# A change to a kernel

A Trainium2 kernel in raw Bass. Each change is traced through the code before it is run; then its result is given, and at the end why.

## The inputs

From the reference program:

~~~python
D_MODEL = 1024
BATCH = 1
SEQ = 256
DEPTH = 2
N_A = DEPTH // 2
N_B = DEPTH - N_A
D_FF = 2816
LRU_WIDTH = D_MODEL
LRU_BLOCKS = 4
LRU_BW = LRU_WIDTH // LRU_BLOCKS
CONV_W = 4
LRU_C = 8.0
N_HEADS = 16
HEAD_DIM = 64
D_ATTN = N_HEADS * HEAD_DIM
Q_BLOCK = 128
EPS = 1e-6
GRID_W = 64
CTX_LEN = 256
FOUR_GROUPS = 4
FOUR_GC = D_MODEL // 8
FOUR_WIDTH = FOUR_GROUPS * FOUR_GC
NA_HEADS = 8
NA_HEAD_DIM = D_MODEL // 16
NA_WIDTH = NA_HEADS * NA_HEAD_DIM
NA_WIN_ROWS = 8
NA_WIN_COLS = 16
POOL_SIZES = (2, 4, 8, 16)
POOL_GC = D_MODEL // len(POOL_SIZES)
MLP_HIDDEN = 4 * D_MODEL
N_MOD = 6
RMS_EPS = 1e-6
N_EVEN = (DEPTH + 1) // 2
N_ODD = DEPTH // 2
_drawn_inputs = setup_inputs
def setup_inputs(seed=0):
    out = dict(first_inputs(seed))
    for name, value in second_inputs(seed + 1).items():
        if name != "x":
            out[name + "_2"] = value
    return out
def setup_inputs(seed=0):
    import zlib
    import numpy as np
    out = dict(_drawn_inputs(seed))
    spreads = {}
    factors = {'ffn1_norm': 8.0,
     'mix_norm': 4.568,
     'a_b_r': 8.0,
     'a_b_i': 8.0,
     'kv_norm': 5.112,
     'k_norm': 8.0,
     'q_norm': 8.0,
     'ffn2_norm': 8.0,
     'norm1_g_2': 7.466,
     'norm2_g_2': 14.7,
     'q_norm_g_2': 24.853,
     'k_norm_g_2': 8.0,
     'rpb_2': 64.0,
     'pool_scale_2': 28.168}
    for name, (base, spread) in spreads.items():
        noise = np.random.default_rng([zlib.crc32(name.encode()), seed]).standard_normal(out[name].shape)
        drawn = base * np.exp(spread * noise) if base else spread * noise
        out[name] = __import__('jax').numpy.asarray(drawn.astype(out[name].dtype))
    for name, factor in factors.items():
        out[name] = (out[name] * factor).astype(out[name].dtype)
    return out
~~~

## The kernel

This version passes the check below. Parts that the changes do not touch are left out, as marked.

~~~python
from contextlib import ExitStack
import numpy as np
from concourse import bass, mybir
F32 = mybir.dt.float32
F32R = mybir.dt.float32r
ALU = mybir.AluOpType
ACT = mybir.ActivationFunctionType
AX_X = mybir.AxisListType.X
P = 128
D = 1024
T = 256
NC = D // P
# ... lines 13 to 15 left out
MLS = MLP // P // 2
CONV = 4
HD = 64
EPS = 1e-6
NMOD = 6
BIG = -1e30
UNIT = 1024
RING = 8
AHEAD = 6
# ... lines 25 to 31 left out
AT = {}
_n = 0
for _name, _count in PHASES:
    AT[_name] = _n
    _n += _count
UNITS = _n
# ... lines 38 to 45 left out
MOD_COLS = [[4, 5, 0, 1, 6, 7], [8, 9, 2, 3, 10, 11], [0, 1, 2, 3, 4, 5], [6, 7, 8, 9, 10, 11]]
CTX_GROUPS = [2, 3]
# ... lines 48 to 53 left out
for _c, (_g, _q) in MOD_UNIT.items():
# ... lines 55 to 67 left out
CC = {"ident": 0, "ones": 128, "tri": 256, "headsum": 384, "stick": 512, "colmask": 896, "headbc": 960}
NCONST = CC["headbc"] + NC * P
NLATE = 1024 + 2 * P
STICK = T + P
TABW = 4 * 6 * HD
TY = {n: NC * i for i, n in enumerate(["cond", "cond2", "negabs", "e", "den", "q", "q2", "poly", "sp8", "nsp8", "relu",
# ... lines 74 to 89 stand in the diff
        self.params_in = sem("params_in")
        self.consts_in = sem("consts_in")
        self.mixer_consts_in = sem("mixer_consts_in")
        self.x_in = sem("x_in")
# ... lines 94 to 100 left out
        self.operand_hi = sem("operand_hi")
        self.operand_ready = sem("operand_ready")
        self.acc_ready = sem("acc_ready")
        self.acc_read = sem("acc_read")
# ... lines 105 to 107 left out
        self.ms_psum = sem("ms_psum")
        self.ms_ready = sem("ms_ready")
        self.root_ready = sem("root_ready")
# ... lines 111 to 125 left out
        self.dve_chain = sem("dve_chain")
# ... lines 127 to 141 left out
        self.head_sq = sem("head_sq")
        self.head_sum = sem("head_sum")
        self.head_ms = sem("head_ms")
        self.head_root = sem("head_root")
        self.head_rs = sem("head_rs")
        self.head_bc = sem("head_bc")
        self.normed = sem("normed")
# ... lines 149 to 151 left out
        self.z_masked = sem("z_masked")
# ... lines 153 to 156 left out
        self.cum_ready = sem("cum_ready")
        self.w_arg = sem("w_arg")
        self.w_ready = sem("w_ready")
        self.o_ready = sem("o_ready")
        self.ctx_full = sem("ctx_full")
        self.ctx_hi = sem("ctx_hi")
        self.ctx_lo = sem("ctx_lo")
# ... lines 164 to 190 left out
def build(nc, stream, x_in, ctx_in, small, consts, late, poolmat, tab, out):
    with ExitStack() as es:
# ... lines 193 to 198 left out
        u_hi_t = sb("u_hi", NC * 2 * T, F32R)
        u_lo_t = sb("u_lo", NC * 2 * T, F32R)
        hid_hi_t = sb("hid_hi", 2 * 512, F32R)
        hid_lo_t = sb("hid_lo", 2 * 512, F32R)
        rstd = sb("rstd", T)
        nrm = sb("nrm", 1024)
# ... lines 205 to 208 left out
        buf = [sb(f"buf{n}", 2048) for n in range(5)]
        buf5 = sb("buf5", NC * (T + CONV - 1))
        psum = es.enter_context(nc.psum_tensor("psum", [P, 8, 512], F32))
        x = x_t[:, :].rearrange("p (k t) -> p k t", k=NC)
        u_hi = u_hi_t[:, :].rearrange("p (k t) -> p k t", k=NC)
        u_lo = u_lo_t[:, :].rearrange("p (k t) -> p k t", k=NC)
        u_hif = u_hi_t[:, :].bitcast(F32).rearrange("p (k t) -> p k t", k=NC)
# ... lines 216 to 220 left out
        t2, sil, h32 = buf5[:, 0:512], buf5[:, 512:768], buf5[:, 768:1280]
        mod_acc = [buf[0][:, 0:512], buf[0][:, 512:1024]]
        ctx_acc = [buf[0][:, 1024:1536], buf[0][:, 1536:2048]]
        ms, root_t = nrm[:, 0:512], nrm[:, 512:1024]
# ... lines 225 to 231 stand in the diff
        headsum = cst[:, CC["headsum"]:CC["headsum"] + P].rearrange("p (k h) -> p k h", k=NC)
        headbc = cst[0:16, CC["headbc"]:CC["headbc"] + NC * P].rearrange("p (k n) -> p k n", k=NC)
        stick = cst[:, CC["stick"]:CC["stick"] + STICK]
        colmask = cst[:, CC["colmask"]:CC["colmask"] + HD]
        def ck(t, k=NC):
            return t[:, :].rearrange("p (k t) -> p k t", k=k)
        def col(name, k=0, n=1):
            return prm[:, COL[name] + k:COL[name] + k + n]
        def ty(name, k=0, n=1):
            return tiny[:, TY[name] + k:TY[name] + k + n]
        def part(l, n, k=None, c=0):
            if k is None:
                return mod[:, l, NC * n:NC * (n + 1), c]
            return mod[:, l, NC * n + k, c:c + 1]
        def half(b):
            return slice(b * 512, (b + 1) * 512)
        def bank2(b):
            return psum[:, b, :].rearrange("p (k t) -> p k t", k=2)
        def over2(row):
            return row.unsqueeze(1).broadcast_to([P, 2, T])
        def sem(name):
            return es.enter_context(nc.semaphore(name))
        S = Signals(sem)
# ... lines 255 to 305 left out
        def _(act):
            sc = nc.scalar
            nxt = [0]
            def split_hi(c):
# ... lines 310 to 317 left out
                sc.activation(w_hi[:, u], raw[:, u], ACT.Copy).then_inc(S.hi_ready, 1)
            def pump_to(last):
                while nxt[0] <= min(last, UNITS - 1):
                    split_hi(nxt[0])
                    nxt[0] += 1
            def x_updated(name, b):
# ... lines 324 to 326 left out
                else:
                    act.wait_ge(S.acc_read, 4 * RD[name] + b + 1)
            def square(n, src, b):
# ... lines 330 to 337 stand in the diff
                    x_updated(name, b)
                    for k in (2 * b, 2 * b + 1):
                        sc.activation(u_hi[:, k, 0:T], x[:, k, :], ACT.Identity, scale=col(gain, k))\
                          .then_inc(S.operand_hi, 1)
# ... lines 342 to 355 stand in the diff
                    sc.activation(u_hi[:, k, 0:T], ck(buf[3])[:, k, :], ACT.Identity, bias=shift(k))\
                      .then_inc(S.operand_hi, 1)
            def swiglu(name):
                c0, h0 = AT[name], STEPS[name]
                def hidden(j):
                    act.wait_ge(S.up_scaled, h0 + j + 1)
                    sc.activation(sil, t2[:, 0:T], ACT.Silu).then_inc(S.gated, 1)
                    act.wait_ge(S.hid_f32, h0 + j + 1)
                    sc.activation(hid_hi[:, j % 2, 0:T], h32[:, 0:T], ACT.Copy).then_inc(S.hid_hi_ready, 1)
                pump_to(c0 + ff_at("down", 0) - 1)
# ... lines 366 to 374 stand in the diff
            def mlp_operand(name, gain, b):
                x_updated(name, b)
                for k in (2 * b, 2 * b + 1):
                    sc.activation(u_hi[:, k, 0:T], x[:, k, :], ACT.Identity, scale=ty(gain, k)).then_inc(S.operand_hi, 1)
                square(NRM[name], x_t, b)
            def sqrelu(name):
                c0, h0 = AT[name], STEPS[name]
                assert nxt[0] == c0 + AHEAD + 2
                last = min(c0 + 4 * MLS - 2 + AHEAD, UNITS)
# ... lines 384 to 394 left out
            def head_norm(name, t, pieces, w):
                for b in range(pieces):
                    act.wait_ge(S.acc_read, 4 * RD["fq2" if name == "q2" else name] + b + 1 + (2 if name == "q2" else 0))
                    sc.activation(buf[4][:, half(b)], t[:, half(b)], ACT.Square).then_inc(S.head_sq, 1)
            def head_root(name, w):
                act.wait_ge(S.head_ms, HN[name] + 1)
                sc.activation(root_t[0:16, 0:w], ms[0:16, 0:w], ACT.Sqrt).then_inc(S.head_root, 1)
            act.wait_ge(S.params_in, 16)
            sc.activation(ty("cond", n=16), col("cond", n=16), ACT.Silu).then_inc(S.cond_silu, 1)
            act.wait_ge(S.lam_abs, 1)
            sc.activation(ty("e", n=NC), ty("negabs", n=NC), ACT.Exp).then_inc(S.lam_exp, 1)
            pump_to(1)
            for b in range(4):
                x_updated("start", b)
                for k in (2 * b, 2 * b + 1):
                    sc.activation(u_hi[:, k, 0:T], x[:, k, :], ACT.Identity, scale=col("ffn1_0", k))\
                      .then_inc(S.operand_hi, 1)
                square(0, x_t, b)
# ... lines 413 to 419 stand in the diff
            xc = ck(buf[0])
            for b in range(4):
                act.wait_ge(S.acc_read, 4 * RD["rec"] + b + 1)
# ... lines 423 to 482 left out
            act.wait_ge(S.acc_ready, 4 * ACC["v"] + 4)
            gain_operand("ffn1_1", "ffn1", norm=False)
            act.wait_ge(S.ctx_in, 16)
            act.wait_ge(S.head_sum, HN["k"] + 1)
            for b in range(4):
                square(NRM["ctx"], buf[3], b)
            pump_to(AT["ffn2"] + 3)
            act.wait_ge(S.ms_ready, NRM["ctx"] + 1)
            sc.activation(root_t[:, T:2 * T], ms[:, T:2 * T], ACT.Sqrt).then_inc(S.root_ready, 1)
# ... lines 492 to 511 stand in the diff
                act.wait_ge(S.e_ready, g + 1)
# ... lines 513 to 529 stand in the diff
            norm_only("ffn3", early=AT["k2"] + AHEAD)
            normed_operand(0, lambda k: part(0, 0, k))
            pump_to(AT["v2"] + 2)
            act.wait_ge(S.ms_psum, NRM["ffn3"] + 1)
# ... lines 534 to 536 left out
            act.wait_ge(S.head_sum, HN["q2"] + 1)
# ... lines 538 to 568 left out
            def na_turn(n):
# ... lines 570 to 573 left out
                dst = pt[h % 2].rearrange("p (k q) -> p k q", k=4)[:, :, qt * P:(qt + 1) * P]
# ... lines 575 to 588 left out
            na_hi(3)
            pump_to(AT["mlp0"] + AHEAD - 1)
            shift_operand(0)
# ... lines 592 to 598 stand in the diff
            v = ck(buf[3])
            for step in range(7):
                if step < 4:
                    for k in (2 * step, 2 * step + 1):
                        act.wait_ge(S.pool_norm, k + 1)
                        sc.activation(v[:, k, :], v[:, k, :], ACT.Identity, bias=part(1, 0, k)).then_inc(S.pool_u, 1)
                if 1 <= step < 5:
                    g = step - 1
                    act.wait_ge(S.pool_turned, g + 1)
                    sc.activation(buf[1][:, half(g)], psum[:, 4 + g, :], ACT.Copy).then_inc(S.pool_tok, 1)
                if 2 <= step < 6:
                    g = step - 2
                    act.wait_ge(S.pooled, g + 1)
                    sc.activation(u_hi[:, 2 * g:2 * g + 2, 0:T], bank2(4 + g), ACT.Copy).then_inc(S.pooled_hi, 1)
                if step >= 3:
# ... lines 614 to 620 stand in the diff
                act.dma_start(out[:, half(b)], x_t[:, half(b)]).then_inc(S.out_done, 16)
        @block.vector
        def _(dve):
# ... lines 624 to 626 left out
            def link(ins):
                chain[0] += 1
                ins.then_inc(S.dve_chain, 1)
                dve.wait_ge(S.dve_chain, chain[0])
# ... lines 631 to 646 left out
            def modulate(c, g, q):
# ... lines 648 to 655 left out
                ctx = f < 2 and idx in CTX_GROUPS
# ... lines 657 to 663 left out
                first = macs[0]
# ... lines 665 to 673 left out
            def pump_to(last):
                while nxt[0] <= min(last, UNITS - 1):
                    split_lo(nxt[0])
                    nxt[0] += 1
            def acc_ready(name, b):
                dve.wait_ge(S.acc_ready, 4 * ACC[name] + b + 1)
            def inverse_root(m, r, y):
                link(ve.reciprocal(y, r))
                link(ve.scalar_tensor_tensor(r, y, -0.5, m, ALU.mult, ALU.mult))
                link(ve.tensor_tensor(r, r, y, ALU.mult))
                return ve.scalar_tensor_tensor(y, r, 1.5, y, ALU.add, ALU.mult)
            def rms(name):
                n = NRM[name]
# ... lines 687 to 693 stand in the diff
                    acc_ready(name, b)
                    if coef is None or isinstance(coef, float):
                        ins = ve.scalar_tensor_tensor(x_t[:, half(b)], psum[:, b, :], coef or 1.0, x_t[:, half(b)],
# ... lines 697 to 701 left out
                    ins.then_inc(S.acc_read, 1)
# ... lines 703 to 739 left out
            def swiglu(name):
# ... lines 741 to 751 left out
                pump_to(c0 + ff_at("down", 0) - 1)
                for j in range(FFS - 2):
                    hidden(j)
# ... lines 755 to 764 stand in the diff
                dve.wait_ge(S.mod_summed, g + 1)
                ve.tensor_tensor(mod[:, l, at:at + 4, 0], psum[:, 6, 0:8].rearrange("p (m t) -> p m t", t=2)[:, :, 0],
                                 prm[:, COL["bmod"] + 48 * l + at:COL["bmod"] + 48 * l + at + 4], ALU.add)\
                  .then_inc(S.mod_read, 1)
            def read_context_modulation(f):
                dve.wait_ge(S.ctx_summed, f + 1)
                for n, idx in enumerate(CTX_GROUPS):
                    at = 4 * MOD_COLS[f][idx]
# ... lines 773 to 782 left out
            def sqrelu(name):
                c0, h0 = AT[name], STEPS[name]
                assert nxt[0] == c0 + AHEAD + 2
                last = min(c0 + 4 * MLS - 2 + AHEAD, UNITS)
# ... lines 787 to 799 left out
            def head_norm(name, t, chunks, w, gain, b0, between=lambda: None):
                n = HN[name]
                dve.wait_ge(S.head_sum, n + 1)
                ve.tensor_scalar(ms[0:16, 0:w], psum[0:16, HEAD_BANK[name], 0:w], 1.0 / HD, EPS, ALU.mult, ALU.add)\
                  .then_inc(S.head_ms, 1)
                dve.wait_ge(S.head_root, n + 1)
                inverse_root(ms[0:16, 0:w], root_t[0:16, 0:w], head_rs[0:16, 0:w]).then_inc(S.head_rs, 1)
                between()
                for b in range(chunks * w // 512):
                    dve.wait_ge(S.head_bc, HNP[name] + b + 1)
                    ve.scalar_tensor_tensor(t[:, half(b)], t[:, half(b)], col(gain), psum[:, b0 + b, :],
                                            ALU.mult, ALU.mult).then_inc(S.normed, 1)
# ... lines 812 to 830 left out
            e, den, q, q2, poly = (ty(n, n=NC) for n in ("e", "den", "q", "q2", "poly"))
# ... lines 832 to 931 left out
            for b in range(4):
                acc_ready("k", b)
                ve.tensor_tensor(ck(buf[1])[:, 2 * b:2 * b + 2, :], bank2(b), over2(rstd[:, :]), ALU.mult)\
                  .then_inc(S.acc_read, 1)
            head_norm("k", buf[1], NC, T, "kg", 0)
            pump_to(AT["ffn2"] + AHEAD - 1)
            for b in range(4):
                acc_ready("v", b)
                ve.tensor_tensor(ck(buf[0])[:, 2 * b:2 * b + 2, :], bank2(4 + b), over2(rstd[:, :]), ALU.mult)\
                  .then_inc(S.acc_read, 1)
            gain_operand_lo("ffn2", "ffn1_1")
            for b in range(4):
                dve.wait_ge(S.v_turned, b + 1)
                ve.tensor_copy(buf[2][:, half(b)], psum[:, b, :]).then_inc(S.v_out, 1)
# ... lines 946 to 976 stand in the diff
                dve.wait_ge(S.z_ready, g + 1)
                if g >= 4:
# ... lines 979 to 1008 stand in the diff
            rms("wo")
            swiglu("ffn3")
            update_x("ffn3", 0.5)
# ... lines 1012 to 1027 left out
            q2 = buf[0][:, 1024:2048]
# ... lines 1029 to 1048 left out
            def na_scores(n):
# ... lines 1050 to 1056 left out
                at = (h % 4) * 6 * HD + (2 - 2 * qt) * HD
# ... lines 1058 to 1119 left out
        def _(pe):
            te = nc.tensor
            def unit_ready(c, i=0):
                pe.wait_ge(S.lo_ready, RING * i + c + 1)
            def operand(name, k):
                pe.wait_ge(S.operand_ready, NC * OPS[name] + k + 1)
            def read(name, b):
                pe.wait_ge(S.acc_read, 4 * RD[name] + b + 1)
            def norm_sum(name):
                n = NRM[name]
                if name in PE_SUMS:
                    for k in range(NC):
                        pe.wait_ge(S.sq_ready, 4 * n + k // 2 + 1)
                        ins = te.matmul(psum[:, NORM_BANK.get(name, 7), 0:T], ones, buf[4][:, k * T:(k + 1) * T], start=k == 0,
                                        stop=k == NC - 1)
                    ins.then_inc(S.ms_psum, 1)
                    return
                pe.wait_ge(S.ssq_ready, POOL_SUMS[name] + 1)
# ... lines 1138 to 1147 stand in the diff
                return te.matmul(dst, w_lo[:, w], hi, start=False, stop=last, skip_group_check=True)
            begun = [-1]
            def all_k(c, i, dst, op=None, w=T):
                unit_ready(c, i)
                for k in range(NC):
                    if op:
# ... lines 1154 to 1159 stand in the diff
                    if free and n % 2 == 0:
                        free(n // 2)
                    ins = product(bank2(b0 + n // 2)[:, n % 2, :], c, n * P, hi, lo, first and n % 2 == 0, last)
                    if last and n % 2:
                        ins.then_inc(S.acc_ready, 1)
            def project(name, op, b0, free=None, hooks={}, first=0, end=NC, unit0=None):
                for k in range(first, end):
                    operand(op, k)
                    one_k((AT[name] if unit0 is None else unit0) + k - first, 0, u_hi[:, k, 0:T], u_lo[:, k, 0:T], b0, k == 0, k == NC - 1,
                          free if k == 0 else None)
                    if k in hooks:
                        hooks[k]()
# ... lines 1172 to 1228 left out
            def sqrelu(name, norm):
# ... lines 1230 to 1241 left out
                pe.wait_ge(S.shift_lo, 1 if name == "mlp0" else 2)
                up_pair(c0, 0, 0, 0, name, between=lambda: norm_sum(norm))
                pe.wait_ge(S.ms_ready, NRM[norm] + 1)
                up_pair(c0 + 2, 0, 1, 1)
                down(0, 0, c0 + 4, first=True)
                with pe.Fori(0, (MLS - 2) // 2) as i:
                    for s in range(2):
                        j, c = 2 + 2 * i + s, c0 + 6 + 4 * s
# ... lines 1250 to 1273 stand in the diff
            swiglu("ffn0", "start")
            project("rec", "mix0", 0, lambda b: read("ffn0", b), hooks={1: lambda: norm_sum("ffn0")})
            pe.wait_ge(S.ms_ready, NRM["ffn0"] + 1)
# ... lines 1277 to 1300 left out
            pe.wait_ge(S.ms_ready, NRM["ffn1"] + 1)
# ... lines 1302 to 1304 left out
            for b in range(4):
                pe.wait_ge(S.normed, HNP["k"] + b + 1)
                for m in range(4):
                    chunk = 4 * (b % 2) + m
                    read("v", chunk // 2)
                    ins = te.transpose(psum[:, b, m * P:(m + 1) * P], v_raw[:, chunk, (b // 2) * P:(b // 2 + 1) * P],
# ... lines 1311 to 1367 stand in the diff
                if n == 0:
                    unit_ready(AT["k2"] + 3)
                if n == 2:
                    pe.wait_ge(S.mod_read, 4 * MODG)
                for k in range(NC):
                    at = ((AT["k2"] + k // 2) % RING) * UNIT + ((k % 2) * 4 + n) * P
                    w, dst = slice(at, at + P), psum[:, 4 + n, T:2 * T]
# ... lines 1375 to 1415 left out
            def token_dft(g):
# ... lines 1417 to 1423 left out
                for qt in range(2):
                    at = qt * 512
# ... lines 1426 to 1448 left out
            q2, k2 = ck(buf[0])[:, 4:8, :], ck(buf[1], 4)
            vt = ck(buf[3], 4)
            pt = [buf[0][:, 0:1024], buf5[:, 1024:2048]]
            def na_scores(n):
                h, qt = n // 2, n % 2
                m, p0 = h // 2, HD * (h % 2)
# ... lines 1455 to 1471 left out
            def na_attend(h):
                m, p0 = h // 2, HD * (h % 2)
# ... lines 1474 to 1522 left out
def weight_stream(w):
    units = np.zeros((UNITS, P, UNIT), np.float32)
    def k_in(m):
        return m.reshape(-1, P, D)
    def n_out(m):
        return m.reshape(NC, P, -1, P).transpose(2, 1, 0, 3).reshape(-1, P, D)
    def blocks(m):
# ... lines 1530 to 1542 left out
        units[c] = mods[48 * (f // 2) + 4 * MOD_COLS[f][g % MODG] + q]
    for m, name in enumerate(["mlp0", "mlp1"]):
        c0 = AT[name]
        u1, u2 = n_out(w["w_mlp1_2"][m]), k_in(w["w_mlp2_2"][m])
        for j in range(MLS):
            c = c0 + 4 * j - 2 * (j > 0)
            units[c:c + 2] = u1[2 * j:2 * j + 2]
            if j:
                units[c + 2:c + 4] = u2[2 * j - 2:2 * j]
        units[c0 + 4 * MLS - 2:c0 + 4 * MLS] = u2[2 * MLS - 2:]
    a_in, w_even, w_kv = w["a_w_in"][0], w["w_in_even_2"][0], w["w_kv"]
# ... lines 1554 to 1562 stand in the diff
    units[AT["v2"]:AT["v2"] + 4] = halves(w_even[:, D + 512:])
    four = w["w_four_2"][0].transpose(1, 0, 2).reshape(P, 4 * P)
    units[AT["four"], :, :2 * P], units[AT["four"] + 1, :, :2 * P] = four[:, :2 * P], four[:, 2 * P:]
# ... lines 1566 to 1584 left out
def shape_constants():
# ... lines 1586 to 1591 left out
        for half in range(2):
# ... lines 1593 to 1601 left out
    cst[:, CC["colmask"]:CC["colmask"] + HD] = np.tile(np.where(window, 0.0, BIG), (2, 1))
# ... lines 1603 to 1610 left out
    for g in range(4):
        w = 2 << g
        lo, hi = np.clip(t - w // 2, 0, T), np.clip(t + w - w // 2, 0, T)
# ... lines 1614 to 1616 left out
def bias_windows(rpb):
# ... lines 1618 to 1620 left out
    for c in range(64):
        at = 64 + 15 - c
# ... lines 1623 to 1644 left out
~~~

## The check

Each version is built for the chip and then run in the instruction-level simulator with its race detector on. The run must end, and the outputs must be finite and agree with the reference within bounds. A version can fail by a data race, a semaphore race, a deadlock, NaN or inf, wrong values, a read of memory that it has not written, or a refusal by the build. The simulator fills memory that was never written with NaN and refuses most reads of bytes that still belong to an earlier tile.

## Change 1, to the kernel above

~~~diff
--- before.py
+++ after.py
@@ -74,16 +74,19 @@
                                        "G1", "Gc", "G2", "H1", "H2", "Gp", "s", "na", "na_rest"])}
 OPS = {n: i for i, n in enumerate("ffn0 mix0 y ffn1 kv ffn2 mix1 att ffn3 even mixed mlp0 mlp1".split())}
 ACC = {n: i for i, n in enumerate("ffn0 rec r i gate wout ffn1 k v ffn2 q wo ffn3 k2 fq2 v2 woe mlp0 pool mlp1".split())}
-RD = {n: i for i, n in enumerate("ffn0 rec gate wout ffn1 k v ffn2 q wo ffn3 k2 fq2 v2 woe mlp0 pool mlp1".split())}
+RD = {n: i for i, n in enumerate("ffn0 rec gate wout ffn1 k v ffn2 wo ffn3 k2 fq2 v2 woe mlp0 pool mlp1".split())}
 NORMS = "start ffn0 wout ffn1 ctx ffn2 wo ffn3 woe mlp0 pool".split()
 NRM = {n: i for i, n in enumerate(NORMS)}
 NORM_BANK = {"ffn3": 0}
 PE_SUMS = ["ffn3", "mlp0"]
 POOL_SUMS = {n: i for i, n in enumerate(n for n in NORMS if n not in PE_SUMS)}
+ROOTS = {n: i for i, n in enumerate(n for n in NORMS if n != "ffn2")}
 TS = T + 2
-HN = {"k": 0, "q": 1, "q2": 2, "k2": 3}
-HNP = {"k": 0, "q": 4, "q2": 8, "k2": 10}
-HEAD_BANK = {"k": 0, "q": 4, "q2": 4, "k2": 5}
+HN = {"k": 0, "qa": 1, "qb": 2, "q2": 3, "k2": 4}
+HNP = {"k": 0, "qa": 4, "qb": 6, "q2": 8, "k2": 10}
+HEAD_BANK = {"k": 0, "qa": 4, "qb": 4, "q2": 4, "k2": 5}
+CTX_FROM = 10
+ATT_PUMP = [AT["wo"] + 4, AT["wo"] + 6] + [AT["ffn3"] + _g for _g in range(6)]
 STEPS = {"ffn0": 0, "ffn1": FFS, "ffn2": 2 * FFS, "ffn3": 3 * FFS, "mlp0": 4 * FFS, "mlp1": 4 * FFS + MLS}
 class Signals:
     def __init__(self, sem):
@@ -225,7 +228,8 @@
         head_rs = buf5[:, 1536:2048]
         n_att = 2 * STICK
         z_slots = [buf[3 + n // 2][:, (n % 2) * n_att:(n % 2 + 1) * n_att] for n in range(4)]
-        sp_slots = [buf5[:, n * n_att:(n + 1) * n_att] for n in range(2)]
+        sp_slots = [buf5[:, 0:n_att], buf5[:, n_att:2 * n_att], nrm[:, 0:n_att]]
+        q_ms, q_root, eps_ms = buf[3][:, 1536:1792], buf[3][:, 1792:2048], buf[4][:, 1536:1792]
         na_slots = [buf5[:, 0:512], buf5[:, 512:1024], nrm[:, 0:512], nrm[:, 512:1024]]
         NA_BANKS = [0, 1, 6, 7]
         ident, ones, tri = (cst[:, CC[n]:CC[n] + P] for n in ("ident", "ones", "tri"))
@@ -330,8 +334,8 @@
                 if b == 0 and n:
                     act.wait_ge(S.ms_psum, n)
                 sc.activation(buf[4][:, half(b)], src[:, half(b)], ACT.Square).then_inc(S.sq_ready, 1)
-            def root(n):
-                act.wait_ge(S.ms_ready, n + 1)
+            def root(name):
+                act.wait_ge(S.ms_ready, NRM[name] + 1)
                 sc.activation(root_t[:, 0:T], ms[:, 0:T], ACT.Sqrt).then_inc(S.root_ready, 1)
             def gain_operand(gain, name, norm=True, early=0):
                 for b in range(4):
@@ -342,14 +346,14 @@
                     if norm:
                         square(NRM[name], x_t, b)
                 pump_to(early - 1)
-                if norm:
-                    root(NRM[name])
+                if norm and name in ROOTS:
+                    root(name)
             def norm_only(name, early=0):
                 for b in range(4):
                     x_updated(name, b)
                     square(NRM[name], x_t, b)
                 pump_to(early - 1)
-                root(NRM[name])
+                root(name)
             def normed_operand(n, shift):
                 for k in range(NC):
                     act.wait_ge(S.full_ready, NC * n + k + 1)
@@ -366,9 +370,15 @@
                 for j in range(FFS - 2):
                     hidden(j)
                     pump_to(c0 + ff_at("down", j + 1) - 1)
+                    if name == "ffn2" and CTX_FROM <= j < CTX_FROM + NC:
+                        context_hi(j - CTX_FROM)
                 hidden(FFS - 2)
                 pump_to(c0 + FFU + 3)
                 hidden(FFS - 1)
+            def context_hi(k):
+                act.wait_ge(S.ctx_full, k + 1)
+                sc.activation(u_hi[:, k, T:2 * T], ck(buf[3])[:, k, :], ACT.Identity, bias=part(0, 0, k, 1))\
+                  .then_inc(S.ctx_hi, 1)
             def shift_operand(l):
                 sc.activation(u_hi[:, :, T:TS], part(l, 3).unsqueeze(2).broadcast_to([P, NC, 2]), ACT.Copy)\
                   .then_inc(S.shift_hi, 1)
@@ -413,7 +423,7 @@
                 if b == 1:
                     pump_to(3)
             pump_to(ff_at("down", 0) - 1)
-            root(0)
+            root("start")
             swiglu("ffn0")
             gain_operand("mix_0", "ffn0", early=AT["rec"] + AHEAD)
             pump_to(AT["rec"] + 7 + 3)
@@ -492,20 +502,27 @@
             swiglu("ffn2")
             gain_operand("mix_1", "ffn2", early=AT["q"] + AHEAD)
             pump_to(AT["q"] + 7)
-            for k in range(NC):
-                act.wait_ge(S.ctx_full, k + 1)
-                sc.activation(u_hi[:, k, T:2 * T], ck(buf[3])[:, k, :], ACT.Identity, bias=part(0, 0, k, 1))\
-                  .then_inc(S.ctx_hi, 1)
-            pump_to(AT["q"] + 7 + 3)
             act.wait_ge(S.ms_psum, NRM["ffn2"] + 1)
-            head_norm("q", buf[0], 4, T)
-            head_root("q", T)
-            pump_to(AT["wo"] + 4)
+            def q_square(b):
+                act.wait_ge(S.acc_ready, 4 * ACC["q"] + b + 1)
+                sc.activation(buf[4][:, (b % 2) * 512:(b % 2 + 1) * 512], psum[:, b, :], ACT.Square).then_inc(S.head_sq, 1)
+            def q_head_root(name):
+                act.wait_ge(S.head_ms, HN[name] + 1)
+                sc.activation(q_root[0:16, :], q_ms[0:16, :], ACT.Sqrt).then_inc(S.head_root, 1)
+            q_square(0)
+            q_square(1)
+            pump_to(AT["wo"] + 1)
+            q_head_root("qa")
+            pump_to(AT["wo"] + 3)
+            act.wait_ge(S.head_sum, HN["qa"] + 1)
+            q_square(2)
+            q_square(3)
+            q_head_root("qb")
             def decay_terms(g):
                 act.wait_ge(S.z_masked, g + 1)
-                if g >= 2:
-                    act.wait_ge(S.cum_ready, g - 1)
-                d = sp_slots[g % 2]
+                if g >= 3:
+                    act.wait_ge(S.cum_ready, g - 2)
+                d = sp_slots[g % 3]
                 sc.activation(d, z_slots[g % 4], ACT.Abs).then_inc(S.z_abs, 1)
                 act.wait_ge(S.z_abs, g + 1)
                 sc.activation(d, d, ACT.Exp, scale=-1.0).then_inc(S.e_ready, 1)
@@ -513,17 +530,16 @@
                 sc.activation(d, d, ACT.Ln, bias=1.0).then_inc(S.l_ready, 1)
             sc.preload_act_table_set("natural_log_exp_and_others")
             decay_terms(0)
-            for g in range(NC + 1):
-                if g:
-                    act.wait_ge(S.w_arg, g)
-                    z = z_slots[(g - 1) % 4]
-                    sc.activation(z, z, ACT.Exp).then_inc(S.w_ready, 1)
-                if g + 1 < NC:
-                    decay_terms(g + 1)
-                if g:
-                    act.wait_ge(S.o_ready, g)
-                    sc.activation(u_hi[:, g - 1, 0:T], psum[:, 4 + 2 * ((g - 1) % 2), 0:T], ACT.Copy)\
-                      .then_inc(S.operand_hi, 1)
+            decay_terms(1)
+            for g in range(NC):
+                if g + 2 < NC:
+                    decay_terms(g + 2)
+                act.wait_ge(S.w_arg, g + 1)
+                z = z_slots[g % 4]
+                sc.activation(z, z, ACT.Exp).then_inc(S.w_ready, 1)
+                pump_to(ATT_PUMP[g])
+                act.wait_ge(S.o_ready, g + 1)
+                sc.activation(u_hi[:, g, 0:T], psum[:, 5, T:2 * T], ACT.Copy).then_inc(S.operand_hi, 1)
             pump_to(AT["ffn3"] + AHEAD - 1)
             gain_operand("ffn2_1", "wo", early=AT["ffn3"] + 4)
             swiglu("ffn3")
@@ -592,7 +608,7 @@
             for b in range(4):
                 mlp_operand("woe", "G2", b)
             pump_to(AT["mlp0"] + AHEAD + 1)
-            root(NRM["woe"])
+            root("woe")
             sqrelu("mlp0")
             norm_only("mlp0")
             shift_operand(1)
@@ -614,7 +630,7 @@
                     mlp_operand("pool", "H2", step - 3)
                     pump_to(AT["mlp1"] + min(step + 1, 5))
             pump_to(AT["mlp1"] + AHEAD + 1)
-            root(NRM["pool"])
+            root("pool")
             sqrelu("mlp1")
             for b in range(4):
                 act.wait_ge(S.acc_read, 4 * RD["mlp1"] + b + 1)
@@ -687,7 +703,7 @@
                 dve.wait_ge(S.ms_psum, n + 1)
                 ve.tensor_scalar(ms[:, 0:T], psum[:, NORM_BANK.get(name, 7), 0:T], 1.0 / D, EPS, ALU.mult, ALU.add)\
                   .then_inc(S.ms_ready, 1)
-                dve.wait_ge(S.root_ready, n + 1)
+                dve.wait_ge(S.root_ready, ROOTS[name] + 1)
                 link(inverse_root(ms[:, 0:T], root_t[:, 0:T], rstd[:, :]))
             def update_x(name, coef=None, banks=range(4)):
                 for b in banks:
@@ -755,10 +771,21 @@
                     pump_to(c0 + ff_at("down", j + 1) - 1)
                     if j in MOD_READ:
                         read_modulation(MODG * int(name[3]) + MOD_READ.index(j))
+                    if name == "ffn2" and CTX_FROM <= j <= CTX_FROM + NC:
+                        context_operand(j - CTX_FROM)
                 hidden(FFS - 2)
                 read_modulation(MODG * int(name[3]) + MODG - 1)
                 pump_to(c0 + FFU + 3)
                 hidden(FFS - 1)
+            def context_operand(k):
+                cx = ck(buf[3])
+                if k < NC:
+                    ve.scalar_tensor_tensor(cx[:, k, :], cx[:, k, :], ty("Gc", k), head_rs[:, T:2 * T],
+                                            ALU.mult, ALU.mult).then_inc(S.ctx_full, 1)
+                if k:
+                    dve.wait_ge(S.ctx_hi, k)
+                    ve.scalar_tensor_tensor(u_lo[:, k - 1, T:2 * T], cx[:, k - 1, :], part(0, 0, k - 1, 1),
+                                            u_hif[:, k - 1, T:2 * T], ALU.add, ALU.subtract).then_inc(S.ctx_lo, 1)
             MOD_READ = [4, 6, 8, 12, 16]
             def read_modulation(g):
                 l, at = g // (2 * MODG), 4 * MOD_COLS[g // MODG][g % MODG]
@@ -946,31 +973,39 @@
             pump_to(AT["ffn2"] + 3)
             dve.wait_ge(S.ms_psum, NRM["ctx"] + 1)
             ve.tensor_scalar(ms[:, T:2 * T], psum[:, 7, 0:T], 1.0 / D, EPS, ALU.mult, ALU.add).then_inc(S.ms_ready, 1)
-            dve.wait_ge(S.root_ready, NRM["ctx"] + 1)
+            dve.wait_ge(S.root_ready, ROOTS["ctx"] + 1)
             rc = head_rs[:, T:2 * T]
             link(inverse_root(ms[:, T:2 * T], root_t[:, T:2 * T], rc))
             swiglu("ffn2")
             update_and_operand("ffn2", "mix1", "mix_1", 0.5)
             pump_to(AT["q"] + AHEAD - 1)
-            rms("ffn2")
+            dve.wait_ge(S.ms_psum, NRM["ffn2"] + 1)
+            ve.tensor_scalar(eps_ms, psum[:, 7, 0:T], EPS / D, EPS * EPS, ALU.mult, ALU.add).then_inc(S.ms_ready, 1)
             pump_to(AT["q"] + 7)
-            cx = ck(buf[3])
-            for b in range(5):
-                if b < 4:
-                    for k in (2 * b, 2 * b + 1):
-                        ve.scalar_tensor_tensor(cx[:, k, :], cx[:, k, :], ty("Gc", k), rc, ALU.mult, ALU.mult)\
-                          .then_inc(S.ctx_full, 1)
-                if b:
-                    for k in (2 * b - 2, 2 * b - 1):
-                        dve.wait_ge(S.ctx_hi, k + 1)
-                        ve.scalar_tensor_tensor(u_lo[:, k, T:2 * T], cx[:, k, :], part(0, 0, k, 1),
-                                                u_hif[:, k, T:2 * T], ALU.add, ALU.subtract).then_inc(S.ctx_lo, 1)
-            for b in range(4):
+            def q_mean(name):
+                dve.wait_ge(S.head_sum, HN[name] + 1)
+                dve.wait_ge(S.ms_ready, NRM["ffn2"] + 1)
+                ve.scalar_tensor_tensor(q_ms[0:16, :], psum[0:16, HEAD_BANK[name], 0:T], 1.0 / HD, eps_ms[0:16, :],
+                                        ALU.mult, ALU.add).then_inc(S.head_ms, 1)
+            def q_scale(name):
+                dve.wait_ge(S.head_root, HN[name] + 1)
+                inverse_root(q_ms[0:16, :], q_root[0:16, :], head_rs[0:16, 0:T]).then_inc(S.head_rs, 1)
+            def q_normed(name, b, spread):
+                dve.wait_ge(S.head_bc, HNP[name] + b % 2 + 1)
+                ve.scalar_tensor_tensor(buf[0][:, half(b)], buf[0][:, half(b)], col("qg"), psum[:, spread, :],
+                                        ALU.mult, ALU.mult).then_inc(S.normed, 1)
+            def q_read(b):
                 acc_ready("q", b)
-                ve.tensor_tensor(ck(buf[0])[:, 2 * b:2 * b + 2, :], bank2(b), over2(rstd[:, :]), ALU.mult)\
-                  .then_inc(S.acc_read, 1)
-            pump_to(AT["q"] + 7 + 3)
-            head_norm("q", buf[0], NC, T, "qg", 4, between=lambda: pump_to(AT["wo"] + 4))
+                link(ve.tensor_copy(buf[0][:, half(b)], psum[:, b, :]))
+            q_read(0)
+            q_read(1)
+            q_mean("qa")
+            q_scale("qa")
+            pump_to(AT["wo"] + 1)
+            q_normed("qa", 0, 6)
+            q_normed("qa", 1, 7)
+            q_read(2)
+            q_read(3)
             def by_head(t):
                 return t.rearrange("p (h c) -> p h c", h=2)
             def mask_scores(g):
@@ -979,30 +1014,39 @@
                     dve.wait_ge(S.o_ready, g - 3)
                 if g == 0:
                     dve.wait_ge(S.mixer_consts_in, 16)
-                b = 2 * (g % 2)
-                ve.scalar_tensor_tensor(by_head(z_slots[g % 4]), psum[:, b:b + 2, 0:STICK], HD ** -0.5,
+                ve.scalar_tensor_tensor(by_head(z_slots[g % 4]), psum[:, 6:8, 0:STICK], HD ** -0.5,
                                         stick.unsqueeze(1).broadcast_to([P, 2, STICK]), ALU.mult, ALU.add)\
                   .then_inc(S.z_masked, 1)
             def softplus(g):
                 dve.wait_ge(S.l_ready, g + 1)
-                d = sp_slots[g % 2]
+                d = sp_slots[g % 3]
                 ve.scalar_tensor_tensor(d, z_slots[g % 4], 0.0, d, ALU.max, ALU.add).then_inc(S.sp_ready, 1)
+            def weight_argument(g):
+                dve.wait_ge(S.cum_ready, g + 1)
+                z = by_head(z_slots[g % 4])
+                ve.tensor_tensor(z[:, :, 0:T], z[:, :, 0:T], bank2(4), ALU.subtract)
+                ve.tensor_tensor(z[:, :, T:STICK], z[:, :, T:STICK], bank2(5)[:, 0, :].rearrange("p (h c) -> p h c", h=2),
+                                 ALU.subtract).then_inc(S.w_arg, 1)
+            q_mean("qb")
             mask_scores(0)
+            q_scale("qb")
             mask_scores(1)
+            pump_to(AT["wo"] + 2)
             softplus(0)
-            for g in range(NC + 1):
-                if g:
-                    dve.wait_ge(S.cum_ready, g)
-                    z, b = by_head(z_slots[(g - 1) % 4]), 4 + 2 * ((g - 1) % 2)
-                    ve.tensor_tensor(z, z, psum[:, b:b + 2, 0:STICK], ALU.subtract).then_inc(S.w_arg, 1)
-                if g + 2 < NC:
-                    mask_scores(g + 2)
+            mask_scores(2)
+            for g in range(NC):
                 if g + 1 < NC:
                     softplus(g + 1)
-                if g:
-                    dve.wait_ge(S.operand_hi, NC * OPS["att"] + g)
-                    ve.tensor_tensor(u_lo[:, g - 1, 0:T], psum[:, b, 0:T], u_hif[:, g - 1, 0:T], ALU.subtract)\
-                      .then_inc(S.operand_ready, 1)
+                weight_argument(g)
+                if g == 0:
+                    q_normed("qb", 2, 0)
+                    q_normed("qb", 3, 1)
+                if g + 3 < NC:
+                    mask_scores(g + 3)
+                pump_to(ATT_PUMP[g])
+                dve.wait_ge(S.operand_hi, NC * OPS["att"] + g + 1)
+                ve.tensor_tensor(u_lo[:, g, 0:T], psum[:, 5, T:2 * T], u_hif[:, g, 0:T], ALU.subtract)\
+                  .then_inc(S.operand_ready, 1)
             pump_to(AT["ffn3"] + AHEAD - 1)
             update_and_operand("wo", "ffn3", "ffn2_1", 1.0)
             pump_to(AT["ffn3"] + 3)
@@ -1138,10 +1182,10 @@
                 if n == 0:
                     pe.wait_ge(S.consts_in, 16)
                 te.matmul(psum[:, 7, 0:T], ones, buf[4][:, 0:T], start=True, stop=True).then_inc(S.ms_psum, 1)
-            def product(dst, c, at, hi, lo, first, last):
+            def product(dst, c, at, hi, lo, first, last, begins=None):
                 w = slice((c % RING) * UNIT + at, (c % RING) * UNIT + at + P)
                 ins = te.matmul(dst, w_hi[:, w], hi, start=first, stop=False, skip_group_check=True)
-                if begun[0] != c:
+                if begun[0] != c if begins is None else begins:
                     ins.then_inc(S.unit_used, 1)
                     begun[0] = c
                 te.matmul(dst, w_hi[:, w], lo, start=False, stop=False, skip_group_check=True)
@@ -1154,6 +1198,16 @@
                         operand(op, k)
                     ins = product(dst, c, k * P, u_hi[:, k, 0:w], u_lo[:, k, 0:w], k == 0, k == NC - 1)
                 return ins
+            def by_chunk(c, op, dsts, done):
+                unit_ready(c + len(dsts) - 1)
+                for k in range(NC):
+                    operand(op, k)
+                    for s in range(len(dsts)):
+                        ins = product(dsts[s], c + s, k * P, u_hi[:, k, 0:T], u_lo[:, k, 0:T],
+                                      k == 0 and s % 2 == 0, k == NC - 1, begins=k == (NC - 1 if s else 0))
+                        if k == NC - 1 and s % 2:
+                            ins.then_inc(done, 1)
+                begun[0] = c + len(dsts) - 1
             def one_k(c, i, hi, lo, b0, first, last, free=None):
                 unit_ready(c, i)
                 for n in range(NC):
@@ -1250,24 +1304,24 @@
                         up_pair(c, i, j, s)
                         down(j - 1, 1 - s, c + 2, i)
                 down(MLS - 1, 1, c0 + 4 * MLS - 2, last=True)
-            def head_sums(name, sq, chunks, w, free):
+            def head_sums(name, sq, chunks, w, free, first=0):
                 b = HEAD_BANK[name]
                 free()
                 if name == "k":
                     pe.wait_ge(S.mixer_consts_in, 16)
                 for m in range(chunks):
                     pe.wait_ge(S.head_sq, HNP[name] + (m * w) // 512 + 1)
-                    ins = te.matmul(psum[0:16, b, 0:w], headsum[:, m, :], sq[:, m * w:(m + 1) * w],
+                    ins = te.matmul(psum[0:16, b, 0:w], headsum[:, first + m, :], sq[:, m * w:(m + 1) * w],
                                     start=m == 0, stop=m == chunks - 1)
                 ins.then_inc(S.head_sum, 1)
-            def head_spread(name, chunks, w, b0, free=lambda b: None):
+            def head_spread(name, chunks, w, b0, free=lambda b: None, first=0):
                 pe.wait_ge(S.head_rs, HN[name] + 1)
                 per = 512 // w
                 for m in range(chunks):
                     b = b0 + m // per
                     if m % per == 0:
                         free(m // per)
-                    ins = te.matmul(psum[:, b, (m % per) * w:(m % per + 1) * w], headbc[:, m, :], head_rs[0:16, 0:w],
+                    ins = te.matmul(psum[:, b, (m % per) * w:(m % per + 1) * w], headbc[:, first + m, :], head_rs[0:16, 0:w],
                                     start=m % per == 0, stop=True, skip_group_check=True)
                     if m % per == per - 1:
                         ins.then_inc(S.head_bc, 1)
@@ -1311,57 +1365,79 @@
                                        ident)
                 ins.then_inc(S.v_turned, 1)
             swiglu("ffn2", "ctx")
-            project("q", "mix1", 0, lambda b: read("ffn2", b), hooks={1: lambda: norm_sum("ffn2")})
+            qb = [bank2(m // 2)[:, m % 2, :] for m in range(NC)]
+            by_chunk(AT["q"], "mix1", qb[:4], S.acc_ready)
+            norm_sum("ffn2")
+            for m in range(4, NC):
+                unit_ready(AT["q"] + m)
+                for k in range(NC):
+                    ins = product(qb[m], AT["q"] + m, k * P, u_hi[:, k, 0:T], u_lo[:, k, 0:T], k == 0 and m % 2 == 0,
+                                  k == NC - 1)
+                if m % 2:
+                    ins.then_inc(S.acc_ready, 1)
+                if m == 4:
+                    head_sums("qa", buf[4], 4, T, lambda: None)
             qt_, kt_ = ck(buf[0]), ck(buf[1])
-            pe.wait_ge(S.ms_ready, NRM["ffn2"] + 1)
-            head_sums("q", buf[4], NC, T, lambda: None)
-            head_spread("q", NC, T, 4)
+            head_spread("qa", 4, T, 6, lambda b: pe.wait_ge(S.ms_ready, NRM["ffn2"] + 1))
+            head_sums("qb", buf[4], 4, T, lambda: pe.wait_ge(S.head_ms, HN["qa"] + 1), 4)
             def scores(g):
-                pe.wait_ge(S.normed, HNP["q"] + g // 2 + 1)
-                if g < 2:
-                    read("q", 3)
-                else:
-                    pe.wait_ge(S.z_masked, g - 1)
+                pe.wait_ge(S.normed, HNP["qa" if g < 4 else "qb"] + 2)
+                if g:
+                    pe.wait_ge(S.z_masked, g)
                 for h in range(2):
-                    b, p0 = 2 * (g % 2) + h, HD * h
-                    te.matmul(psum[:, b, 0:T], kt_[p0:p0 + HD, g, 0:P], qt_[p0:p0 + HD, g, :], start=True, stop=True)
-                    ins = te.matmul(psum[:, b, T:STICK], kt_[p0:p0 + HD, g, P:T], qt_[p0:p0 + HD, g, P:T],
+                    p0 = HD * h
+                    te.matmul(psum[:, 6 + h, 0:T], kt_[p0:p0 + HD, g, 0:P], qt_[p0:p0 + HD, g, :], start=True, stop=True)
+                for h in range(2):
+                    p0 = HD * h
+                    ins = te.matmul(psum[:, 6 + h, T:STICK], kt_[p0:p0 + HD, g, P:T], qt_[p0:p0 + HD, g, P:T],
                                     start=True, stop=True)
                 ins.then_inc(S.z_ready, 1)
             def sums_after(g):
                 pe.wait_ge(S.sp_ready, g + 1)
-                if g < 2:
-                    pe.wait_ge(S.normed, HNP["q"] + 4)
-                else:
-                    operand("att", g - 2)
-                for h in range(2):
-                    b, s = 4 + 2 * (g % 2) + h, sp_slots[g % 2][:, h * STICK:(h + 1) * STICK]
-                    te.matmul(psum[:, b, 0:T], tri, s[:, 0:T], start=True, stop=False, skip_group_check=True)
-                    te.matmul(psum[:, b, P:T], ones, s[:, T:STICK], start=False, stop=False, skip_group_check=True)
-                    ins = te.matmul(psum[:, b, T:STICK], tri, s[:, T:STICK], start=False, stop=True,
-                                    skip_group_check=True)
-                ins.then_inc(S.cum_ready, 1)
+                if g == 0:
+                    pe.wait_ge(S.head_ms, HN["qb"] + 1)
+                s = sp_slots[g % 3].rearrange("p (h c) -> p h c", h=2)
+                te.matmul(bank2(4), tri, s[:, :, 0:T], start=True, stop=False, skip_group_check=True)
+                te.matmul(bank2(4)[:, :, P:T], ones, s[:, :, T:STICK], start=False, stop=True, skip_group_check=True)
+                if g:
+                    operand("att", g - 1)
+                te.matmul(psum[:, 5, 0:T].rearrange("p (h c) -> p h c", h=2), tri, s[:, :, T:STICK], start=True, stop=True,
+                          skip_group_check=True).then_inc(S.cum_ready, 1)
             def attend(g):
                 pe.wait_ge(S.w_ready, g + 1)
-                for h in range(2):
-                    p0, f = HD * h, (2 * g + h) * HD
-                    w = z_slots[g % 4][:, h * STICK:(h + 1) * STICK]
-                    dst = psum[p0:p0 + HD, 4 + 2 * (g % 2), 0:T]
-                    te.matmul(dst, buf[2][:, f:f + HD], w[:, 0:T], start=True, stop=False, skip_group_check=True)
-                    ins = te.matmul(dst[:, P:T], buf[2][:, D + f:D + f + HD], w[:, T:STICK], start=False, stop=True,
-                                    skip_group_check=True)
+                for part_, (v0, at, end) in enumerate(((0, 0, T), (D, T, STICK))):
+                    for h in range(2):
+                        p0, f = HD * h, (2 * g + h) * HD
+                        w = z_slots[g % 4][:, h * STICK + at:h * STICK + end]
+                        ins = te.matmul(psum[p0:p0 + HD, 5, T + part_ * P:2 * T], buf[2][:, v0 + f:v0 + f + HD], w,
+                                        start=part_ == 0, stop=part_ == 1, skip_group_check=True)
                 ins.then_inc(S.o_ready, 1)
+            def out_products(k, blocks):
+                c = AT["wo"] + k
+                unit_ready(c)
+                for n in blocks:
+                    ins = product(bank2(n // 2)[:, n % 2, :], c, n * P, u_hi[:, k, 0:T], u_lo[:, k, 0:T],
+                                  k == 0 and n % 2 == 0, k == NC - 1)
+                    if k == NC - 1 and n % 2:
+                        ins.then_inc(S.acc_ready, 1)
             scores(0)
             scores(1)
-            for g in range(NC + 1):
-                if g + 2 < NC:
-                    scores(g + 2)
-                if g < NC:
-                    sums_after(g)
+            scores(2)
+            for g in range(NC):
+                sums_after(g)
+                if g == 0:
+                    head_spread("qb", 4, T, 0, first=4)
+                if g + 3 < NC:
+                    scores(g + 3)
                 if g:
-                    attend(g - 1)
-            pe.wait_ge(S.z_masked, NC)
-            project("wo", "att", 0)
+                    if g == 1:
+                        pe.wait_ge(S.normed, HNP["qb"] + 2)
+                    out_products(g - 1, range(4))
+                attend(g)
+                if g:
+                    out_products(g - 1, range(4, NC))
+            operand("att", NC - 1)
+            out_products(NC - 1, range(NC))
             swiglu("ffn3", "wo")
             pe.wait_ge(S.ctx_lo, NC)
             for n in range(4):
@@ -1554,9 +1630,10 @@
     gate = k_in(a_in[:, :D])
     units[AT["gate"]:AT["gate"] + 6], units[AT["gate_end"]:AT["gate_end"] + 2] = gate[:6], gate[6:]
     whole = {"rec": a_in[:, D:], "wout": w["a_w_out"][0], "k": w_kv[:, :D], "v": w_kv[:, D:],
-             "q": w["b_w_q"][0], "wo": w["b_w_o"][0], "fq2": w_even[:, :D], "woe": w["w_out_even_2"][0]}
+             "wo": w["b_w_o"][0], "fq2": w_even[:, :D], "woe": w["w_out_even_2"][0]}
     for name, m in whole.items():
         units[AT[name]:AT[name] + 8] = k_in(m)
+    units[AT["q"]:AT["q"] + 8] = n_out(w["b_w_q"][0])
     for name, m in {"r": w["a_w_r"][0], "i": w["a_w_i"][0], "pool": w["w_pool_2"][0]}.items():
         units[AT[name]:AT[name] + 2] = blocks(m)
     units[AT["k2"]:AT["k2"] + 4] = halves(w_even[:, D:D + 512])
~~~

### Trace

**Step 1. Hunks in order.**
- Tables: `RD` loses "q". `ROOTS` skips "ffn2". `HN`, `HNP` and `HEAD_BANK` split q into qa and qb. `CTX_FROM` and `ATT_PUMP` are new.
- Views: `sp_slots` gains `nrm[:, 0:768]`. `q_ms`, `q_root` sit in buf[3] 1536:2048; `eps_ms` in buf[4] 1536:1792.
- ACT: `root(name)`; context hi moves into swiglu ffn2; `q_square` reads PSUM; qa/qb roots; attention loop with decay two groups ahead.
- DVE: `root_ready` by `ROOTS`; context scale/lo in ffn2; `eps_ms`; unscaled q copies; masks from banks 6,7; cumulative sums from banks 4 and 5.
- PE: `product(begins=)`, `by_chunk`, `first=` for the head helpers, q by output chunk, scores in 6,7, sums in 4 and 5 left, attend in 5 right, wo products interleaved in 0..3.
- Host: q units by `n_out`.

**Step 2. Counts.** `ms_ready` for ffn2 still rises once (eps_ms), so `NRM` holds. The ffn2 root is gone on ACT (`name in ROOTS`) and `rms("ffn2")` is gone on DVE, so `ROOTS` matches. `acc_read` loses 4 for q, as `RD` does. `normed`: k 4, qa 6, qb 8, then q2 from 8. `acc_ready` for q: s=1 and s=3 at k=7, then m=5 and 7, four in all. For wo, k=7 with odd n gives four.

**Step 3. Algebra of q.** q = raw·r with r² = 1/(m+EPS). The wanted value q/√(q²/HD+EPS) equals raw/√(raw²/HD + EPS(m+EPS)). `EPS / D, EPS * EPS` gives EPS·m+EPS². It agrees. In the qa pass, rows 8..15 of the head sum are zero and give finite roots that the spread does not use. `n_out` puts chunk m in unit m with k at `k * P`, which is the offset `product` receives.

**Step 4. `by_chunk` flags and ring.** Bank 0: s=0,k=0 starts; s=1,k=0 has no start, finds its bits clear and overwrites. Neither starts again, so no partial sum is lost. `unit_used` rises for s=0 at k=0, and for s=1,2,3 at k=7. At s=1,k=7 the three products of s=0,k=7 are already issued ahead, so unit q+0 is done but for in-order completion. `begun` ends at c+3, and m=4 raises it again. Does any pump depend on more? ACT and DVE reach q+3 before by_chunk, and q+7 needs only q begun. No cycle.

**Step 5. Bank 1 at k=0.** The old `free` waits `read("ffn2", b)` are removed. At k=0 the PE waits only for `operand("mix1", 0)` and writes banks 0 and 1. If DVE updates half 1 before it emits the lo part of half 0, its in-order queue puts the bank 1 read first. That body of `update_and_operand` is left out; the removed context loop had just such a `range(5)` stagger. Banks 2 and 3 begin after all eight operands, so all four updates are behind them. The bank 1 question stays open on an unseen line.

**Step 6. Context in ffn2.** FFS = 22, so j runs to 19. ACT uses j=10..17 and DVE 10..18, eight chunks plus the last lo. ACT waits `ctx_full` k+1, and DVE waits `ctx_hi` k for the previous chunk. At j=12 DVE first waits `mod_summed`; ACT could not pass hidden(13) without DVE's `up_scaled` anyway, so no new cycle. `rc` is buf5 1792:2048, clear of t2, sil and h32 (0:1280). Where Gc is written is left out.

**Step 7. q squares against q copies.** ACT: `act.wait_ge(S.acc_ready, 4 * ACC["q"] + b + 1)` then reads bank b. DVE: `acc_ready("q", b)` then reads bank b too. Nothing orders these two reads. The Trainium skill's PSUM page says two engines on one bank and quadrant collide even read against read. As bytes nothing conflicts, since neither writes. Whether the race detector counts read pairs is not shown. This is a real exposure.

**Step 8. qa/qb chain.** PE head_sums qa waits `head_sq` 5 and 6, which ACT gives after ms_psum. `q_square(2)` reuses buf[4] 0:512 behind `head_sum` qa. DVE q_mean qa waits head_sum and `ms_ready`, the latter covering the RAW on `eps_ms`. Spread qa writes 6 and 7 behind `ms_ready` of ffn2, so DVE's read of bank 7 is done. head_sums qb on bank 4 waits `head_ms` qa. `head_rs` is rewritten in q_scale("qb") only after `head_bc` for both qa chunks. `mask_scores(2)` overwrites buf[4] 0:768 after q_mean qb waited for its sums. Slot 3 is buf[4] 768:1536, below eps_ms. ACT's q_head_root qb precedes its decay terms, while DVE needs only PE's scores(0) before q_scale qb. Closed.

**Step 9. Attention start.** scores(0) waits normed 6. scores(1) waits z_masked 1, scores(2) waits 2. ACT runs decay 0 and 1; DVE masks 0, 1, then softplus 0 and mask 2. g=0: decay(2) finds z_masked 3. sums_after(0) waits sp_ready 1 and head_ms qb, so bank 4 is free. Spread qb writes 0 and 1, whose copies precede softplus(0) on DVE and whose squares gave head_sq. DVE finishes w_arg(0), then normalises qb. scores(3) needs z_masked 3, present. attend(0) waits w_ready 1.

**Step 10. Bank 5.** sums_after(1) writes bank 4 after attend(0) waited w_ready, thus after DVE's read. It writes bank 5 left only after `operand("att", 0)`, which follows ACT's copy and DVE's subtraction. attend(g) starts on bank 5 right after DVE read the left half. The starts of the two heads are in different quadrants and precede the accumulating part, whose columns have bits set. ACT's and DVE's reads are ordered by `operand_hi`. Widths: T+P to 2T is 128, equal to T:STICK.

**Step 11. Middle and last trips.** g=2: `ATT_PUMP` is ffn3+0, reusing wo+0, so wo+1 must have begun. That happens in `out_products(1, range(4))`, before attend(2), needing only operand att 1. g=7: ffn3+5 needs wo+6 begun, reached in PE's trip 7. decay(5) reuses slot 2 after cum_ready 3. mask(7) at g=4 waits o_ready 4, attend(3) done. out_products(0) on banks 0,1 waits normed 8; banks 2,3 were copied and squared before.

**Step 12. Space of slot 2.** nrm 0:768 covers ms and part of root_t. The context root was consumed before ffn2, and `rms("wo")` writes after all sums. `weight_argument` signals on its second subtraction only; both are on DVE's strict FIFO, so the first is ahead of it.

**Step 13. Weighing.** No certain failure was found. The riskiest new access is the unordered pair of reads of bank b in `q_square` and `q_read`; it fails only if read pairs count as a bank conflict. Next is bank 1 at by_chunk k=0, resting on an unseen order. The bank 5 reuse is closed by `operand("att", g - 1)`. The forecast is a pass, with a data race as the main alternative.

Verdict before the run: it passes the check (chance of passing: 66 in 100).

### Result

The version failed with a data race.

~~~text
PsumBankConflict: PSUM bank conflict (core 0): Activation READ(psum) and the earlier DVE READ(psum) both use PSUM bank 0, partitions 0-31, and nothing orders them: the earlier instruction is DVE instruction #865 and engine Activation is only synchronized with DVE instructions through #859.
Prior Instruction I-4570 : DVE TensorCopy wait:S[acc_ready]>=41 out=[dt.float32@buf0_set:[[2048, 128], [1, 512]]] in=[dt.float32@psum_set:[[4096, 128], [1, 512]]]  update:S[dve_chain]++1
Current Instruction I-1465 : ACT Activation wait:S[acc_ready]>=41 out=[dt.float32@buf4_set:[[2048, 128], [1, 512]]] in=[dt.float32@psum_set:[[4096, 128], [1, 512]], 0, 1, 0] func=ActivationFunctionType.Square  update:S[head_sq]++1
~~~

## Trying a fix

Step 7 found this fault. DVE's `TensorCopy` #865 in `q_read` and the Activation `Square` in `q_square` both wait only for `acc_ready` 41, then read bank 0. Ordering one read behind the other is required; `head_sq` already counts each square, so `q_read` can wait on it.

~~~diff
--- before.py
+++ after.py
@@ -997,4 +997,5 @@
             def q_read(b):
                 acc_ready("q", b)
+                dve.wait_ge(S.head_sq, HNP["qa"] + b + 1)
                 link(ve.tensor_copy(buf[0][:, half(b)], psum[:, b, :]))
             q_read(0)
~~~

Waits for `head_sq` 5 to 8 put each copy behind the square of its own bank. Squares 0 and 1 need nothing from the copies; squares 2 and 3 need `head_ms` of qa, which DVE gives before `q_read(2)`. ACT's pump to wo+3 now precedes that read, likely without needing DVE beyond wo+1. Later attention hazards appear ordered, so a pass is likelier than a second, hidden fault. Chance of passing: 80 in 100.

The patched version passed the check.

The run confirms that ordering each `q_read` copy behind the square of its bank clears the conflict; the patched version was not run on a chip. The wait cures the fault for all four banks and makes `acc_ready("q", b)` redundant. It forbids the overlap of a bank's copy with the square of that bank, which was the fault. It also holds `q_read(2)` behind ACT's `pump_to(AT["wo"] + 3)`. That this pump needs nothing later from DVE was a guess at left-out lines.

## Why change 1 failed

Two engines may not touch one PSUM bank and 32-partition quadrant unordered, reads included, as the Trainium skill's PSUM page states. A chip is exposed too: overlapping reads raise `PSUM_COLLISION` and mostly return wrong data. Nothing in this version keeps the two reads apart.

Before the change ACT waited `acc_read`, which DVE raised as it left the bank, and squared buf[0] in SBUF, so only DVE read the bank.

The trace in hindsight. Step 7 found the exact pair, "Nothing orders these two reads", and cited the page's read-against-read rule. It then left open "Whether the race detector counts read pairs". Step 13 turned that into "No certain failure was found" and forecast a pass. The assumption left unchecked was that a hazard without a byte conflict might not count. The missing order did not depend on the schedule, and the result counts such a pair as a data race.

Step 5 left open a second possible fault, bank 1 at k=0 of `by_chunk` without `read("ffn2", b)`. The patched version keeps those lines, and its run reported no missing order there. The deciding body of `update_and_operand` is not printed, so the printed code does not show what orders bank 1. The counts in step 2 and the values 5 and 6 for `head_sq` in step 8 hold on recount.

To carry over. When a change lets a second engine read a PSUM bank directly, look for a wait that orders it against the first engine's read. Two waits on the producer's same semaphore value order neither reader, and read against read in the same bank and 32-partition quadrant still conflicts.
